# A change to a kernel

A Trainium2 kernel in raw Bass. Each change is traced through the code before it is run; then its result is given, and at the end why.

## The inputs

From the reference program:

~~~python
D_MODEL = 1024
BATCH = 1
SEQ = 256
DEPTH = 1
DEC_BATCH = 8
DEC_SEQ = 4
PAST_LEN = 2048
PAGE_SIZE = 128
DN_HEADS = 4
DN_DK = 128
DN_DV = 128
DN_KEY = DN_HEADS * DN_DK
DN_VAL = DN_HEADS * DN_DV
DN_CONV = 4
DN_CONV_DIM = 2 * DN_KEY + DN_VAL
DN_CHUNK = 64
SSM_INNER = D_MODEL
SSM_HEADDIM = 64
SSM_HEADS = SSM_INNER // SSM_HEADDIM
SSM_GROUPS = 2
SSM_STATE = 128
SSM_CONV = 4
SSM_CONV_DIM = SSM_INNER + 2 * SSM_GROUPS * SSM_STATE
SSM_CHUNK = 64
MOE_GROUPS = 4
MOE_PER_GROUP = 8
MOE_EXPERTS = MOE_GROUPS * MOE_PER_GROUP
MOE_TOPK = 2
MOE_FF = D_MODEL // 4
EPS = 1e-6
IN_SIZES = (DN_CONV_DIM, DN_VAL, DN_HEADS, DN_HEADS,
            SSM_CONV_DIM, SSM_INNER, SSM_HEADS,
            D_MODEL, D_MODEL)
D_IN_PROJ = sum(IN_SIZES)
kernel_name = 'hybrid_gdn_ssd_hmoe_adaln_step'
~~~

The reference program's inputs, by name, type and shape:

~~~text
x_prompt: float32 [1, 256, 1024]
x_sample: float32 [8, 4, 1024]
c_prompt: float32 [1, 1024]
c_sample: float32 [8, 1024]
state_dn_conv: float32 [1, 8, 3, 1536]
state_dn_rec: float32 [1, 8, 4, 128, 128]
state_ssm_conv: float32 [1, 8, 3, 1536]
state_ssm_rec: float32 [1, 8, 16, 64, 128]
w_ada: float32 [1, 1024, 6144]
b_ada: float32 [1, 6144]
norm_mix_w: float32 [1, 1024]
w_in: float32 [1, 1024, 6680]
dn_conv_w: float32 [1, 4, 1536]
dn_A_log: float32 [1, 4]
dn_dt_bias: float32 [1, 4]
dn_norm_w: float32 [1, 128]
w_dn_out: float32 [1, 512, 1024]
ssm_conv_w: float32 [1, 4, 1536]
ssm_conv_b: float32 [1, 1536]
ssm_A_log: float32 [1, 16]
ssm_dt_bias: float32 [1, 16]
ssm_D: float32 [1, 16]
ssm_norm_w: float32 [1, 1024]
w_ssm_out: float32 [1, 1024, 1024]
w_out: float32 [1, 1024, 1024]
norm_ffn_w: float32 [1, 1024]
w_group_router: float32 [1, 1024, 4]
b_group_router: float32 [1, 4]
w_expert_router: float32 [1, 1024, 32]
b_expert_router: float32 [1, 32]
w_exp_gate: float32 [1, 32, 1024, 256]
w_exp_up: float32 [1, 32, 1024, 256]
w_exp_down: float32 [1, 32, 256, 1024]
w_ada_final: float32 [1024, 2048]
b_ada_final: float32 [2048]
final_norm_w: float32 [1024]
~~~

## The kernel

This version passes the check below. Parts that the changes do not touch are left out, as marked.

~~~python
from contextlib import ExitStack
import concourse.bass as bass
from concourse import mybir
F32 = mybir.dt.float32
I32 = mybir.dt.int32
ALU = mybir.AluOpType
ACT = mybir.ActivationFunctionType
AX = mybir.AxisListType
P = 128
D = 1024
KT = D // P
SEQ = 256
NB, NT = 8, 4
SMP = NB * NT
TOK = SEQ + SMP
TILES = [(0, P), (P, P), (SEQ, SMP)]
HF = P // 2
ORDER = [2, 0, 1]
NC = 1 + NB
# ... lines 20 to 22 left out
HD = 64
NG = DH + SH
QKV = 1536
NQ = QKV // P
NU = 2 * NQ
# ... lines 28 to 32 left out
ADA_N = 512
WN = 256
E = 32
EG, EPG = 4, 8
FF = 256
FT = FF // P
PAIRS = 2 * TOK
# ... lines 40 to 46 stand in the diff
C_Z, C_A, C_B, C_XBC, C_DT, C_GATE = 1536, 2048, 2052, 2056, 4616, 4632
RUNS = [(4, 0), (5, C_XBC)]
NP = 36
# ... lines 50 to 56 left out
def hybrid_step(nc, T, O):
    ctx = ExitStack()
    with ctx:
        def sb(name, shape, dt=F32):
            return ctx.enter_context(nc.sbuf_tensor(name, shape, dt))
        sems = {}
        def S(name):
            if name not in sems:
                sems[name] = ctx.enter_context(nc.semaphore(name))
            return sems[name]
        ident = sb("ident", [P, P])
        ones = sb("ones", [P, P])
        tri = sb("tri", [P, P])
# ... lines 70 to 76 left out
        level = sb("level", [P, 7, P])
# ... lines 78 to 81 left out
        xT = sb("xT", [P, KT, TOK])
# ... lines 83 to 90 left out
        wsm = sb("wsm", [P, KT, 24])
        MIX = 30600
        NA = MIX + (NU + ZT) * TOK
        arena = sb("arena", [P, NA])
        def carve(at, *shape, parts=P):
            n = 1
            for d in shape:
                n *= d
            assert at + n <= NA, (at, shape)
            ap = arena[0:parts, at:at + n]
            if len(shape) == 2:
                ap = ap.rearrange("p (a b) -> p a b", b=shape[1])
            if len(shape) == 3:
                ap = ap.rearrange("p (a b c) -> p a b c", b=shape[1], c=shape[2])
            return ap, at + n
        CO, at = carve(MIX, NU, TOK)
        ZC, at = carve(at, ZT, TOK)
        at = 0
        ada_ring, w_ring = [], []
        for _ in range(2):
            v, at = carve(at, KT, ADA_N)
            ada_ring.append(v)
        for _ in range(2):
            v, at = carve(at, KT, WN)
            w_ring.append(v)
        cst, _ = carve(KT * ADA_N, NU, P, parts=27)
        U, at = carve(at, NU, ROW)
        cv_at = at
        cv, at = carve(at, NQ, CROW)
# ... lines 120 to 123 left out
        HN_AT = MIX - KT * TOK
        c_tok, _ = carve(HN_AT, D, parts=NC)
        HN, _ = carve(HN_AT, KT, TOK)
        sq, q = carve(at, KT, TOK)
        c_new, _ = carve(q, NU, 27)
        x_tok, at = carve(at, 3, D)
        assert at <= HN_AT
        at = 0
        Sin, at = carve(at, DH, NB, P)
        gate_ring = [carve(at + i * KT * P, KT, P)[0] for i in range(4)]
        Hs, at = carve(at, 4, NB, P)
        Hs_g = (Hs, carve(0, 4, NB, P)[0])
        HsT, at = carve(at, NB, 4 * P)
        hT_out, _ = carve(at, KT, P)
        D2, at = carve(at, 8, P)
        YI, _ = carve(at, 2, 512)
        EB, at = carve(at, 8, P)
        Qd, at = carve(at, DH, P)
        CBd, _ = carve(at, 8, P)
        Lt, at = carve(at, DH, P)
        Mk, at = carve(at, DH, P)
        CE, _ = carve(at, 8, P)
        CE_s, _ = carve(at, NB, SMP)
        Y, at = carve(at, DH, P)
        Yt, at = carve(at, DH, P)
        Wt, at = carve(at, DH, P)
        kTok, at = carve(at, DH, P)
        vTok, at = carve(at, DH, P)
        Yt_c, Y_c, Mk_c, L_c = (m[:, :, c:c + HF] for m in (Yt, Mk) for c in (0, HF))
        R, at = carve(at, DH, P)
        xdt, at = carve(at, 8, HD)
        xw, at = carve(at, 8, HD)
        vnew, at = carve(at, DH, P)
        kd, at = carve(at, DH, P)
        qe, at = carve(at, DH, P)
        Vm, at = carve(at, DH, 2, P)
        Bm, _ = carve(at, 2, P)
        gu_at = at + 2 * P
        GU, _ = carve(gu_at, NG + DH, SMP, parts=SMP)
        at += NB * P
        Bt, at = carve(at, P)
        rs, at = carve(at, DH, P)
        sqm, at = carve(at, DH, P)
        Km, at = carve(at, NB, DH, SMP)
# ... lines 168 to 170 left out
        Rs, _ = carve(at - NB * DH * SMP, DH, P)
        o_s, _ = carve(at - NB * DH * SMP, DH, SMP)
        Sd, at = carve(at, DH, P)
        hT, at = carve(at, SH, HD)
        assert at <= HN_AT
        w_dn, _ = carve(DH * D, DH, D)
        w_so = [carve((k if k < DH else k + DH) * D, D)[0] for k in range(KT)]
        w_o, at = carve(3 * DH * D + 2 * 8 * P, KT, D)
        merged, at = carve(at, KT, TOK)
# ... lines 180 to 232 stand in the diff
        sp = sb("sp", [P, 3, NG])
        t1 = sb("t1", [P, 3, NG])
        t2 = sb("t2", [P, 3, NG])
# ... lines 236 to 238 left out
        dte = sb("dte", [P, 3, NG])
        beta = sb("beta", [P, 3, DH])
        nbeta = sb("nbeta", [P, 3, DH])
# ... lines 242 to 247 stand in the diff
            k = -(-n * width // 512)
            v = ps[0:parts, i:i + k, :].rearrange("p a (h c) -> p (a h) c", c=width)
            return v[:, 0:n, 0:cols]
        SSD_S = ((0, 3, 0, 1, 4, 5, 7, (0, 0)), (CBd, CE, R))
        SSD_P = ((3, 3, P, 4, 6, 4, 6, (0, 3)), (CBd2, CE2, Rs))
        GB = 7
        DN_S, DN_P = (4, 5, 6), (2, 1, 0)
# ... lines 255 to 261 stand in the diff
            wg_, wu_ = (T[n][0].rearrange("e (p k) f -> p e k f", p=P) for n in ("w_exp_gate", "w_exp_up"))
            wd_ = T["w_exp_down"][0].rearrange("e (k p) f -> p e k f", p=P)
            def expert(idx, s, end=None):
                wgu, wd = ex[s]
                if end is not None:
                    e.wait_ge(S("gu_mm"), end)
                for dst, src in ((wgu[:, 0:KT, :], wg_), (wgu[:, KT:2 * KT, :], wu_), (wd, wd_)):
                    if end is not None and src is wd_:
                        e.wait_ge(S("down_mm"), end)
                    load(dst, src[:, bass.ds(idx, 1)].rearrange("p e k f -> p (e k) f"), f"ex_ld{s}")
            def next_expert(idx, s):
                end = e.value_load(tab[0:1, 1, bass.ds(idx - ESLOT, 1)], min_val=1, max_val=MAXWIN)
                expert(idx, s, end)
            e.wait_ge(S("ssm_mm"), KT)
            expert(0, 0)
            expert(1, 1)
            e.wait_ge(S("merged"), KT)
            expert(2, 2)
            expert(3, 3)
# ... lines 281 to 286 stand in the diff
                    next_expert(e.snap(i * ESLOT + s, min_val=0, max_val=E - 1), s)
            for idx in range(E // ESLOT * ESLOT, E):
                next_expert(idx, idx % ESLOT)
            for t, (o, p) in enumerate(TILES):
                e.wait_ge(S("o_tok"), 2 * t + 2)
                if t < 2:
                    store(O["y_p"][0, o:o + p, :], o_tok[0:p, t, :])
                else:
                    store(O["y_s"].rearrange("b t d -> (b t) d"), o_tok[0:p, t, :])
# ... lines 296 to 300 left out
        def tail_pool(e, link):
            g = nc.gpsimd
            e.wait_ge(S("y_out"), 6)
            e.wait_ge(S("o_out"), 3)
            e.wait_ge(S("x2"), KT)
# ... lines 306 to 326 stand in the diff
            e.wait_ge(S("ht_out"), 2)
            for m in range(KT):
# ... lines 329 to 337 left out
                l.then_inc(S("ssm_mm"), 1)
            e.wait_ge(S("wo_ld"), 16)
# ... lines 340 to 346 stand in the diff
                if m >= 2:
                    e.wait_ge(S("x2"), m - 1)
                    mean_square(2, m - 2)
                for k in range(KT):
                    l = mm(ps[:, 4 + m % 2, 0:TOK], w_o[:, k, m * P:(m + 1) * P], merged[:, k, :], start=(k == 0), stop=(k == KT - 1))
# ... lines 352 to 390 stand in the diff
                e.wait_ge(S("pt"), n + 1)
                for j in range(2):
                    for m in range(4):
                        r = slice(CW * m, CW * (m + 1))
                        mm(ps[:, m, j * SEQ:(j + 1) * SEQ], y_row[r, j * P:(j + 1) * P], PT[r, 0:SEQ], start=False, stop=last and j == 1)
                for m in range(4):
                    r = slice(CW * m, CW * (m + 1))
# ... lines 398 to 418 stand in the diff
                gate_up = wgu.rearrange("p (g k) f -> p g k f", g=2)
                with e.Fori(first, end) as c:
                    e.wait_ge(S("xwin"), c + 1)
                    for k in range(KT):
                        for q in range(4):
                            f = P * (q % 2) + HF * (q // 2)
                            at = (k % 2) * P + (k // 2) * CW
                            l = mm(ps[CW * q:CW * (q + 1), 5, 0:P].rearrange("p (g f) -> p g f", g=2), xwin[:, at:at + CW],
                                   gate_up[:, :, k, f:f + HF], start=(k == 0), stop=(k == KT - 1))
                    l.then_inc(S("gu_mm"), 1)
                    combined(c)
                    e.wait_ge(S("h_row"), c + 1)
# ... lines 431 to 444 stand in the diff
                    e.wait_ge(S(f"ex_ld{s}"), i * 48 + (48 + (64 if s < 4 else 0)))
# ... lines 446 to 462 stand in the diff
                mean_square(3, k, 6)
            e.wait_ge(S("y_fin"), 1)
            e.wait_ge(S("x_mod"), 3 * KT)
            for t, (o, p) in enumerate(TILES):
                for half in range(2):
# ... lines 468 to 471 left out
        def tail_act(e, inverse_root, prompt_modulated):
# ... lines 473 to 478 left out
            for k in range(KT):
                e.wait_ge(S("x2"), k + 1)
                act(H2[:, k, :], xT[:, k, :], ACT.Square).then_inc(S("sq"), 1)
            e.wait_ge(S("ms_mm"), 2)
            inverse_root(rstd[:], ps[:, 0, 0:TOK], D, "root")
            prompt_modulated(H2, SHIFT2, 2)
            for t, (o, p) in enumerate(TILES):
# ... lines 486 to 518 stand in the diff
            for t, (o, p) in enumerate(TILES):
                for half in range(2):
                    i = 2 * t + half
                    e.wait_ge(S("ot_mm"), i + 1)
                    act(o_tok[0:p, t, half * 512:(half + 1) * 512], ps[0:p, 2 + i, :], ACT.Copy).then_inc(S("o_tok"), 1)
        def tail_dve(e, link, norm_scale, modulated, samples_modulated):
            v = nc.vector
            tt, ts, stt = v.tensor_tensor, v.tensor_scalar, v.scalar_tensor_tensor
# ... lines 527 to 535 left out
            def gated_add(m, src, gate, sem):
# ... lines 537 to 542 left out
                tt(xT[:, m, SEQ:TOK], xT[:, m, SEQ:TOK], mtmp[:, 0, 0:SMP], ALU.add).then_inc(S(sem), 1)
# ... lines 544 to 548 left out
            e.wait_ge(S("root"), 2)
            modulated(H2)
# ... lines 551 to 561 stand in the diff
                link(v.tensor_reduce(out=maximum, in_=src, op=ALU.max, axis=AX.X))
                link(tt(out, src, maximum.unsqueeze(2).broadcast_to([P, 3, n]), ALU.is_equal))
                for t in range(3):
                    l = stt(out[:, t, :], out[:, t, :], -float(2 * E), iota[:, 0:n], ALU.mult, ALU.add)
# ... lines 566 to 573 left out
            link(tt(em4, em4, r_g.unsqueeze(3).broadcast_to([P, 3, EG, EPG]), ALU.add))
            first_of(r_o1, r_em, r_m[:, 1, :], E)
            link(stt(r_em, r_o1, 2 * NEG, r_em, ALU.mult, ALU.add))
            first_of(r_o2, r_em, r_m[:, 2, :], E)
            link(tt(r_m[:, 6, :], r_m[:, 2, :], r_m[:, 1, :], ALU.subtract))
# ... lines 579 to 584 stand in the diff
            link(v.tensor_reduce(out=r_m[:, 3, :], in_=r_g2, op=ALU.add, axis=AX.X))
            link(stt(r_m[:, 3, :], r_m[:, 6, :], 1.0, r_m[:, 3, :], ALU.add, ALU.mult))
# ... lines 587 to 593 stand in the diff
            link(stt(r_q, iota[:, 1:9].unsqueeze(1).broadcast_to([P, E, 8]), float(CW),
                     r_n[:, 0, :].unsqueeze(2).broadcast_to([P, E, 8]), ALU.mult, ALU.is_lt))
            link(v.tensor_reduce(out=r_n[:, 2, :], in_=r_q, op=ALU.add, axis=AX.X))
            link(v.tensor_tensor_scan(out=r_n[:, 3, :], data0=r_c, data1=r_n[:, 2, :], initial=0.0, op0=ALU.mult, op1=ALU.add))
            link(tt(r_n[:, 3, :], r_n[:, 3, :], iota[:, 0:E], ALU.add))
# ... lines 599 to 605 stand in the diff
                link(v.tensor_reduce(out=r_m[:, at_, :], in_=oh, op=ALU.add, axis=AX.X))
            pos = r_m[:, 7:9, :].rearrange("p c t -> p (c t)")
# ... lines 608 to 626 stand in the diff
                tt(h_row[:], h_row[:], ps[:, 5, HF:P], ALU.mult).then_inc(S("h_row"), 1)
                e.wait_ge(S("comb_mm"), c + 2)
                ts(PT, iota[:, 0:TOK], slot_tab[:, 0, bass.ds(c, 1)], slot_tab[:, 1, bass.ds(c, 1)], ALU.is_equal,
                   ALU.mult).then_inc(S("pt"), 1)
# ... lines 631 to 637 stand in the diff
            for k in range(3):
                prompt_add(k)
# ... lines 640 to 654 left out
            e.wait_ge(S("root"), 3)
            modulated(y_fin)
            samples_modulated(y_fin, SHIFT_F, 3)
            e.nop().then_inc(S("y_fin"), 1)
        @block.sync
        def _(e):
            def load(dst, src, s):
                e.dma_start(dst, src).then_inc(S(s), 16)
            stores = [0]
            def store(dst, src):
                e.dma_start(dst, src).then_inc(S("stored"), 16)
                stores[0] += 1
# ... lines 667 to 737 left out
            e.wait_ge(S("stored"), 64)
# ... lines 739 to 745 left out
            e.wait_ge(S("stored"), 16 * stores[0])
# ... lines 747 to 765 left out
            e.wait_ge(S("sd_new"), 2)
            store(O["dn_rec_p"][0, 0].rearrange("h k v -> k h v"), Sd)
# ... lines 768 to 774 stand in the diff
            n = [0]
            def link(ins):
                n[0] += 1
                ins.then_inc(S("pool_chain"), 1)
                e.wait_ge(S("pool_chain"), n[0])
# ... lines 780 to 826 left out
            e.nop().then_inc(S("consts"), 1)
# ... lines 828 to 832 left out
            e.nop().then_inc(S("c_new"), 1)
# ... lines 834 to 838 left out
            g.tensor_tensor(out=GU[:, NG:, :], in0=beta[0:SMP, 2, :].unsqueeze(2).broadcast_to([SMP, DH, SMP]),
                            in1=ident[0:SMP, 0:SMP].unsqueeze(1).broadcast_to([SMP, DH, SMP]), op=ALU.mult).then_inc(S("sum_rows"), 1)
# ... lines 841 to 845 left out
            e.nop().then_inc(S("km"), 1)
            e.wait_ge(S("vnew"), 1)
            for h in range(DH):
                link(g.tensor_tensor(out=Vm[:, h], in0=vnew[:, h:h + 1, :].broadcast_to([P, 2, P]),
                                     in1=pair[:].unsqueeze(2).broadcast_to([P, 2, P]), op=ALU.mult))
                e.nop().then_inc(S("vm"), 1)
            for h in range(2):
# ... lines 853 to 857 left out
                e.nop().then_inc(S("bm"), 1)
                e.wait_ge(S("hst_mm"), 8 * (h + 1))
                for j in range(4):
                    link(g.tensor_tensor(out=Hs_g[h][:, j], in0=Hs_g[h][:, j],
                                         in1=drep[:, 4 * h + j, 0:NB].unsqueeze(2).broadcast_to([P, NB, P]), op=ALU.mult))
                    e.nop().then_inc(S("hs_decayed"), 1)
            tail_pool(e, link)
        @block.tensor
        def _(e):
            mm, tr = nc.tensor.matmul, nc.tensor.transpose
# ... lines 868 to 880 left out
            tr(ps[:, 0, 128:128 + B_ROWS], tabB, ident[0:B_ROWS, 0:B_ROWS]).then_inc(S("first_mm"), 1)
# ... lines 882 to 887 left out
            def ada_transposed(slot, bank):
                tr(ps[:, bank, P:2 * P], mod_rows[:, slot, :], ident[:, :]).then_inc(S("mod_mm"), 1)
            e.wait_ge(S("cT"), 1)
            for i in range(2):
# ... lines 892 to 898 left out
                if i == 0:
                    e.wait_ge(S("x_ld"), 48)
                    for k in range(KT):
                        if k >= 4:
                            e.wait_ge(S("xT"), k - 3)
# ... lines 904 to 906 left out
            e.wait_ge(S("sq"), 1)
# ... lines 908 to 912 left out
            e.wait_ge(S("xT"), 8)
# ... lines 914 to 952 left out
            for m in range(2 * DH):
                if m >= 2:
                    e.wait_ge(S("qk_ln"), m - 1)
                mm(ps[:, m % 2, 0:TOK], ones[:, :], sq[:, m, :], start=True, stop=True).then_inc(S("qk_mm"), 1)
# ... lines 957 to 965 left out
            mm(ps[0:SH, 7, 0:NB], G[0:SMP, 2, DH:NG], seq_of[:], start=True, stop=True).then_inc(S("sums_mm"), 1)
# ... lines 967 to 1051 left out
            def o_squares(n, t, bank):
                p = TILES[t][1]
                e.wait_ge(S("o_sq"), n + 1)
                mm(heads(bank, DH, p), ones[:, :], sqm[:, :, 0:p], start=True, stop=True).then_inc(S("o_ms"), 1)
# ... lines 1056 to 1074 left out
            for n, t in enumerate(ORDER):
# ... lines 1076 to 1086 left out
                if t == 2:
                    e.wait_ge(S("sum_rows"), 1)
                    mm(heads(0, DH, p), ones[0:p, :], GU[:, 0:DH, :], start=True, stop=True).then_inc(S("dn_sums"), 1)
# ... lines 1090 to 1138 left out
                else:
                    blocks = [(h, slice(HF * b, HF * (b + 1))) for h in range(DH) for b in range(2)]
                    def half(bank, h, rows):
# ... lines 1142 to 1249 left out
        def _(e):
            act = nc.scalar.activation
            n_ = [0]
            def link(ins):
                n_[0] += 1
                ins.then_inc(S("act_chain"), 1)
                e.wait_ge(S("act_chain"), n_[0])
            e.wait_ge(S("c_ld"), 32)
            act(c_tok, c_tok, ACT.Silu).then_inc(S("c_silu"), 1)
            for k in range(KT):
                e.wait_ge(S("x_mm"), k + 1)
                act(xT[:, k, :], ps[:, k % 4 + 2, 0:TOK], ACT.Copy).then_inc(S("xT"), 1)
            e.wait_ge(S("xT"), KT)
            e.wait_ge(S("x_mm"), KT)
            act(sq, xT[:], ACT.Square).then_inc(S("sq"), 1)
# ... lines 1265 to 1281 left out
            def evac(i, kind, blocks=1, before=3):
                for m in range(4):
                    if m == 2:
                        for a in range(blocks):
                            e.wait_ge(S("ada_mm"), i * blocks + (before + a + 1))
                            act(mod_rows[:, a, :], ps[:, 6 + a, 0:P], ACT.Copy).then_inc(S("mod_row"), 1)
                    e.wait_ge(S("proj_mm"), i * 4 + (m + 1))
                    src = ps[:, 2 + m, 0:TOK]
                    if kind[0] == "u":
# ... lines 1291 to 1293 left out
                        act(dst[:, SROW:ROW].rearrange("p (b t) -> p b t", t=STEP)[:, :, HALO:STEP],
                            src[:, SEQ:TOK].rearrange("p (b t) -> p b t", t=NT), ACT.Copy).then_inc(S("proj_read"), 1)
                    else:
                        dst = ZC[:, bass.ds(i * 4 + (m + kind[1]), 1), :].rearrange("p a n -> p (a n)")
                        act(dst, src, kind[0]).then_inc(S("proj_read"), 1)
            def mod_evac(i, blocks=1, before=3):
                for a in range(blocks):
                    e.wait_ge(S("mod_mm"), i * blocks + (before + a + 1))
                    act(modT[:, bass.ds(i * 4 + (32 if a else 12), 4), :],
                        ps[:, 6 + a, P:2 * P].rearrange("p (m c) -> p m c", c=CPAD)[:, :, 0:NC], ACT.Copy).then_inc(S("mod_read"), 1)
            def conv_silu(first, bias):
                for m in range(NQ):
                    e.wait_ge(S("cv"), first + m + 1)
# ... lines 1307 to 1326 left out
            act(sq, CO[:, 0:2 * DH, :], ACT.Square).then_inc(S("qk_sq"), 1)
# ... lines 1328 to 1330 left out
            for m in range(2 * DH):
                e.wait_ge(S("qk_mm"), m + 1)
                act(sq[:, m, :], ps[:, m % 2, 0:TOK], ACT.Ln, bias=eps_c[:]).then_inc(S("qk_ln"), 1)
            e.wait_ge(S("qk_ln"), 2 * DH)
            act(sq, sq, ACT.Exp, scale=-0.5).then_inc(S("qk_root"), 1)
# ... lines 1336 to 1345 left out
            act(EL2[:].rearrange("p a b -> p (a b)"), ps[:, 1, 0:NG * NB], ACT.Exp).then_inc(S("sums"), 1)
            for i in range(NU // 4):
                e.wait_ge(S("cstate_mm"), i + 1)
                act(cst[:, 4 * i:4 * i + 4, :].rearrange("p a b -> p (a b)"), ps[0:27, i % 2, :], ACT.Copy).then_inc(S("cstate"), 1)
# ... lines 1350 to 1354 left out
            def ssd_decays(n, t, g):
# ... lines 1356 to 1358 left out
                if t == 2:
                    for b in range(NB):
                        e.wait_ge(S("hst_mm"), 8 * g + b + 1)
                        act(HsT[:, b, :], ps[:, 5 + b % 2, :], ACT.Copy).then_inc(S("hst"), 1)
                    e.wait_ge(S("inter_mm"), g + 2)
                    act(YI, ps[:, 6:8, :], ACT.Copy).then_inc(S("inter"), 1)
            def ssd_norm(n, t, g):
# ... lines 1366 to 1368 left out
                act(sqm[:, :, 0:p], R_[:, :, 0:p], ACT.Square).then_inc(S("y_sq"), 1)
# ... lines 1370 to 1373 left out
            def gates(first, end):
                for j in range(first, end):
                    e.wait_ge(S("gate_mm"), j + 1)
                    act(ZC[:, 12 + j, :], ps[:, GB, 0:TOK], ACT.Copy).then_inc(S("gate_read"), 1)
            lv = 0
            for n, t in enumerate(ORDER):
# ... lines 1380 to 1391 left out
                if t == 2:
                    act(Yt[0:p, :, 0:p], heads(0, DH, p, p), ACT.Copy).then_inc(S("yt"), 1)
                    e.wait_ge(S("w_mm"), 1)
                    act(Wt[0:p, :, 0:p], heads(1, DH, p, p), ACT.Copy).then_inc(S("w"), 1)
                    lv += 1
                else:
                    act(Yt_c, heads(0, DH, HF, P, HF), ACT.Copy).then_inc(S("yt"), 1)
                    for l in range(1, 7):
                        e.wait_ge(S("w_mm"), lv + 1)
                        r = slice(0 if l < 6 else HF, P)
                        act(Wt[r, :, 0:HF], ps[r, 1, 0:DH * HF].rearrange("p (h c) -> p h c", c=HF), ACT.Copy).then_inc(S("w"), 1)
# ... lines 1403 to 1416 left out
                act(vnew, heads(0, DH, P), ACT.Copy).then_inc(S("vnew"), 1)
# ... lines 1418 to 1421 left out
                if t == 2:
                    e.wait_ge(S("inter_mm"), 1)
                    act(YI, ps[:, 6:8, :], ACT.Copy).then_inc(S("inter"), 1)
                    e.wait_ge(S("o_sum"), 1)
                    act(sqm[:, :, 0:p], o_s, ACT.Square).then_inc(S("o_sq"), 1)
                else:
                    e.wait_ge(S("o_mm"), n + 1)
                    act(sqm[:, :, 0:p], heads(bo, DH, p), ACT.Square).then_inc(S("o_sq"), 1)
# ... lines 1430 to 1442 left out
            for i in range(2):
                e.wait_ge(S("ht_mm"), i + 1)
                act(hT_out[:, 4 * i:4 * i + 4, :].rearrange("p a b -> p (a b)"), ps[:, 2 + i, :], ACT.Copy).then_inc(S("ht_out"), 1)
            tail_act(e, inverse_root, prompt_modulated)
        @block.vector
        def _(e):
            v = nc.vector
            tt, ts, stt = v.tensor_tensor, v.tensor_scalar, v.scalar_tensor_tensor
            n_ = [0]
            def link(ins):
                n_[0] += 1
                ins.then_inc(S("dve_chain"), 1)
                e.wait_ge(S("dve_chain"), n_[0])
# ... lines 1456 to 1461 left out
            e.nop().then_inc(S("col"), 1)
# ... lines 1463 to 1477 left out
            def modulated(out):
                for k in range(KT):
                    tt(out[:, k, :], xT[:, k, :], rstd[:], ALU.mult).then_inc(S("x_scaled"), 1)
# ... lines 1481 to 1487 left out
            e.wait_ge(S("root"), 1)
            modulated(HN)
            samples_modulated(HN, SHIFT1, 1)
            e.nop().then_inc(S("hn"), 1)
# ... lines 1492 to 1511 left out
            e.nop().then_inc(S("gsm_arg"), 1)
# ... lines 1513 to 1521 left out
            e.nop().then_inc(S("gates"), 1)
            e.wait_ge(S("consts"), 2)
            tt(GM[:], G[0:SMP, 2, :].unsqueeze(2).broadcast_to([SMP, NG, NB]),
               seq_of[:].unsqueeze(1).broadcast_to([SMP, NG, NB]), ALU.mult).then_inc(S("gates"), 1)
            for first, conv in ((0, colA[:, A_CONV:A_CONV + 48]), (NQ, colB[:, B_CONV:B_CONV + 48])):
                for m in range(NQ):
                    tile = first + m
                    e.wait_ge(S("proj_read"), tile + 1 + (4 if first else 0))
# ... lines 1530 to 1541 left out
            e.nop().then_inc(S("qk_normed"), 1)
# ... lines 1543 to 1551 left out
            e.nop().then_inc(S("dte_arg"), 1)
# ... lines 1553 to 1557 left out
            e.nop().then_inc(S("drep"), 1)
# ... lines 1559 to 1590 left out
            def ssd_y(n, t, g):
# ... lines 1592 to 1598 left out
                if t == 2:
                    for a in range(2):
                        half = slice(HD * a, HD * (a + 1))
# ... lines 1602 to 1630 left out
            for n, t in enumerate(ORDER):
# ... lines 1632 to 1665 left out
                e.nop().then_inc(S("y0"), 1)
# ... lines 1667 to 1680 left out
                e.nop().then_inc(S("r"), 1)
                for l_ in range(1, 7 if t != 2 else 2):
# ... lines 1683 to 1689 left out
                    if t == 2:
                        tt(Y[0:p, :, 0:p], Y[0:p, :, 0:p], heads(2, DH, p, p), ALU.subtract).then_inc(S("y_up"), 1)
                    elif l_ < 6:
# ... lines 1693 to 1695 left out
                        e.nop().then_inc(S("y_up"), 1)
                    else:
                        ts(Y[lo, :, hi], heads(2, DH, HF, P, HF)[lo], -1.0, None, ALU.mult).then_inc(S("y_up"), 1)
# ... lines 1699 to 1715 left out
                if t == 2:
# ... lines 1717 to 1726 left out
                    e.nop().then_inc(S("o_sum"), 1)
# ... lines 1728 to 1744 left out
                e.nop().then_inc(S("o_out"), 1)
# ... lines 1746 to 1775 left out
~~~

## The check

Each version is built for the chip and then run in the instruction-level simulator with its race detector on. The run must end, and the outputs must be finite and agree with the reference within bounds. A version can fail by a data race, a semaphore race, a deadlock, NaN or inf, wrong values, a read of memory that it has not written, or a refusal by the build. The simulator fills memory that was never written with NaN and refuses most reads of bytes that still belong to an earlier tile. The race detector takes semaphore waits and drains, with what follows from them, as order. Queue order serves between TensorE's matmuls and transposes, except in the row-tile case below; on another engine it does not order a compute instruction's write after an earlier compute instruction's read, whatever the distance. It also counts as data races, when nothing orders them, two engines on one PSUM bank and 32-partition quadrant, reads included; two matmuls from different row tiles of one tiling mode into one bank and quadrant; and two Pool instructions in which different Q7 cores both read or both write the same 16 partitions, the cores being counted from each operand's start partition. A wait on an engine's compute instruction covers its earlier compute instructions. Most reads of SBUF or PSUM bytes last written under another tensor's name are refused, padding included.

## Change 1, to the kernel above

~~~diff
--- before.py
+++ after.py
@@ -40,7 +40,7 @@
 CW = 32
 NWIN = 52
 MAXWIN = E + PAIRS // CW
-ESLOT = 6
+ESLOT = 7
 EXW = 3 * D * FF // P
 EPS = 1e-6
 NEG = -1.0e30
@@ -180,53 +180,56 @@
         assert at <= MIX
         w_o_at = 3 * DH * D + 2 * 8 * P
         mtmp, q = carve(3 * DH * D + 8 * P, 2, TOK)
-        LG, q = carve(q, 3, EG + E)
-        iota, q = carve(q, TOK)
-        assert q <= w_o_at
+        assert q <= w_o_at - 120
         xg, q = carve(3 * DH * D, 2 * P)
+        xg2, q = carve(q, 2 * P)
         xwin, q = carve(q, 2 * P)
         y_row, q = carve(q, 2 * P)
         assert q <= 3 * DH * D + 8 * P
         ex = []
-        for at in (0, EXW, MIX, MIX + EXW, w_o_at, w_o_at + EXW):
+        ex_at = w_o_at - 120
+        h2_at = MIX + 2 * EXW
+        for at in (0, EXW, MIX, MIX + EXW, ex_at, ex_at + EXW, ex_at + 2 * EXW):
             wgu, at = carve(at, 2 * KT, FF)
-            wd, at = carve(at, FT, D)
+            wd, _ = carve(at if len(ex) < 6 else h2_at, FT, D)
             ex.append((wgu, wd))
-        h2_tok, q = carve(w_o_at + 2 * EXW, 3, D)
+        assert at <= MIX
+        h2_tok, q = carve(ex_at + 2 * EXW, 3, D)
+        assert q <= MIX
+        H2, q = carve(h2_at, KT, TOK)
+        lg_row, q = carve(q, TOK, parts=EG + E)
+        q = h2_at
+        r_eq, q = carve(q, 3, E)
+        r_sp, q = carve(q, 3, E)
+        r_n, q = carve(q, 4, E)
+        r_c, q = carve(q, E)
+        r_w, q = carve(q, 2, 6)
+        GE, q = carve(q, 6, NWIN + 1)
+        r_q, _ = carve(q, E, 8)
         A6, q = carve(q, 6, NWIN)
         B6, q = carve(q, 6, CW)
-        pm6, q = carve(q, 6, CW)
-        pm, q = carve(q, 3, CW)
-        slot_tab, q = carve(q, 2, NWIN)
-        assert q <= MIX
-        H2, q = carve(MIX + 2 * EXW, KT, TOK)
-        lg_row, q = carve(q, TOK, parts=EG + E)
-        tid, q = carve(q, 2, 3)
-        q = MIX + 2 * EXW
-        r_em, q = carve(q, 3, E)
-        r_eq, q = carve(q, 3, E)
-        r_o1, q = carve(q, 3, E)
-        r_o2, q = carve(q, 3, E)
-        r_sp, q = carve(q, 3, E)
-        r_g, q = carve(q, 3, EG)
-        r_g2, q = carve(q, 3, EG)
-        r_m, q = carve(q, 10, 3)
-        r_n, q = carve(q, 4, E)
-        r_c, q = carve(q, E)
-        r_q, q = carve(q, E, 8)
-        r_w, q = carve(q, 2, 6)
-        GE, q = carve(q, 6, NWIN + 1)
-        AV, q = carve(q, 6, 2, NWIN)
-        assert q <= MIX + 2 * EXW + KT * TOK
-        y_fin, _ = carve(0, KT, TOK)
+        AV, q = carve(q, 2, 6, NWIN)
+        assert q <= h2_at + KT * TOK
+        y_fin, q = carve(0, KT, TOK)
+        sq3, q = carve(q, KT, TOK)
+        assert q <= EXW
         o_tok, _ = carve(EXW, 3, D)
+        h2_rows = nc.dram_tensor("h2_rows", [4 * TOK, 2 * P], F32, kind="Internal").ap()
         w_rt = sb("w_rt", [P, KT, EG + E])
         b_rt = sb("b_rt", [P, EG + E])
         valid = sb("valid", [P, 3])
         tab = sb("tab", [P, 3, E], I32)
         h_row = sb("h_row", [P, HF])
         hact = sb("hact", [P, HF])
-        PT = level[:].rearrange("p l n -> p (l n)")[:, 0:TOK]
+        late = level[:].rearrange("p l n -> p (l n)")
+        PT, iota = late[:, 0:TOK], late[:, TOK:2 * TOK]
+        LG = late[:, 2 * TOK:2 * TOK + 108].rearrange("p (t x) -> p t x", t=3)
+        slot_tab = late[:, 2 * TOK + 108:2 * TOK + 108 + 2 * NWIN].rearrange("p (a w) -> p a w", a=2)
+        tid = late[:, 800:806].rearrange("p (c t) -> p c t", c=2)
+        quarter = late[:, 806:807]
+        idx = sb("idx", [P, NWIN], I32)
+        idx_now = sb("idx_now", [P, 1], I32)
+        idx_seen = sb("idx_seen", [1, 1], I32)
         bias_row = sb("bias_row", [P, NG])
         alog_row = sb("alog_row", [P, NG])
         dcol = sb("dcol", [SH, NC])
@@ -242,6 +245,12 @@
         elast = sb("elast", [P, 2, NG])
         GM = sb("GM", [SMP, NG, NB])
         EL2 = sb("EL2", [P, NG, NB])
+        spare = (EL2[:].rearrange("p a b -> p (a b)"), wsm[:].rearrange("p a b -> p (a b)"))
+        def scratch(i, at, a, b):
+            return spare[i][:, at:at + a * b].rearrange("p (a b) -> p a b", a=a)
+        r_em, r_m = scratch(0, 0, 3, E), scratch(0, 3 * E, 10, 3)
+        r_g, r_g2 = scratch(0, 126, 3, EG), scratch(0, 138, 3, EG)
+        r_o1, r_o2 = scratch(1, 0, 3, E), scratch(1, 3 * E, 3, E)
         drep = sb("drep", [P, KT, NC])
         ps = ctx.enter_context(nc.psum_tensor("ps", [P, 8, 512], F32))
         def heads(i, n, cols, parts=P, width=P):
@@ -255,7 +264,7 @@
         wi = T["w_in"][0].rearrange("(k p) n -> p k n", p=P)
         block = ctx.enter_context(nc.Block())
         rec_stores = [0]
-        def tail_loads(e, load, store):
+        def tail_loads(e, load, store, stores):
             e.wait_ge(S("y_out"), 6)
             e.wait_ge(S("o_out"), 3)
             load(w_o, T["w_out"][0].rearrange("(k p) n -> p k n", p=P), "wo_ld")
@@ -281,6 +290,16 @@
             e.wait_ge(S("x2"), KT)
             expert(4, 4)
             expert(5, 5)
+            e.wait_ge(S("h2_tok"), 6)
+            for t, (o, p) in enumerate(TILES):
+                store(h2_rows[4 * o:4 * (o + p), :].rearrange("(p q) n -> p (q n)", q=4), h2_tok[0:p, t, :])
+            rec_stores.append(stores[0])
+            e.wait_ge(S("stored"), 16 * rec_stores[1])
+            wgu, wd = ex[6]
+            load(wgu[:, 0:KT, :], wg_[:, 6], "ex_ld6")
+            load(wgu[:, KT:2 * KT, :], wu_[:, 6], "ex_ld6")
+            e.wait_ge(S("count_mm"), 3)
+            load(wd, wd_[:, 6], "ex_ld6")
             e.wait_ge(S("tab"), 1)
             with e.Fori(1, E // ESLOT) as i:
                 for s in range(ESLOT):
@@ -306,21 +325,26 @@
             link(g.iota(iota, pattern=[[1, TOK]], base=0, channel_multiplier=0, allow_small_or_imprecise_dtypes=True))
             link(g.iota(tid, pattern=[[0, 2], [P, 3]], base=0, channel_multiplier=1, allow_small_or_imprecise_dtypes=True))
             link(g.memset(LG, 0.0))
+            for q in range(4):
+                link(g.memset(quarter[CW * q:CW * (q + 1)], float(q)))
             e.nop().then_inc(S("iota"), 1)
             e.wait_ge(S("stored"), 16 * rec_stores[0])
             g.memset(y_row, 0.0).then_inc(S("y_row"), 1)
             g.memset(PT, 0.0).then_inc(S("pt"), 1)
-            def picked(n):
-                g.tensor_tensor(out=pm6, in0=B6, in1=A6[:, :, bass.ds(n, 1)].broadcast_to([P, 6, CW]), op=ALU.mult).then_inc(S("pm6"), 1)
-                e.wait_ge(S("pm6"), n + 1)
-                g.tensor_tensor(out=pm, in0=pm6[:, 0:3, :], in1=pm6[:, 3:6, :], op=ALU.add).then_inc(S("pm"), 1)
-            e.wait_ge(S("placed"), 1)
-            picked(0)
+            def gathered(rows):
+                g.indirect_dma_start(xg, None, h2_rows, bass.IndirectOffsetOnAxis(rows, 0)).then_inc(S("xg_ld"), 16)
+            e.wait_ge(S("stored"), 16 * rec_stores[1])
+            e.wait_ge(S("idx"), 1)
+            gathered(idx[:, 0:1])
+            e.wait_ge(S("xg"), 1)
+            gathered(idx[:, 1:2])
             chunks = e.value_load(tab[0:1, 1, E - 1:E], min_val=1, max_val=MAXWIN)
             with e.Fori(0, chunks) as c:
-                e.wait_ge(S("pick_mm"), c + 1)
-                e.wait_ge(S("pm"), c + 1)
-                picked(c + 1)
+                e.wait_ge(S("xg"), c + 2)
+                g.tensor_copy(out=idx_now[:], in_=idx[:, bass.ds(c + 2, 1)]).then_inc(S("idx"), 1)
+                e.wait_ge(S("idx"), c + 2)
+                g.tensor_tensor(out=idx_seen[:], in0=idx[0:1, 0:1], in1=idx[0:1, 0:1], op=ALU.add)
+                gathered(idx_now[:])
         def tail_pe(e):
             mm, tr = nc.tensor.matmul, nc.tensor.transpose
             e.wait_ge(S("wso_ld"), 16 * KT)
@@ -340,7 +364,7 @@
             e.wait_ge(S("merged"), KT)
             def mean_square(n, k, bank=0):
                 e.wait_ge(S("sq"), 1 + KT * (n - 2) + k + 1)
-                l = mm(ps[:, bank, 0:TOK], ones[:, :], H2[:, k, :], start=(k == 0), stop=(k == KT - 1))
+                l = mm(ps[:, bank, 0:TOK], ones[:, :], (H2 if n == 2 else sq3)[:, k, :], start=(k == 0), stop=(k == KT - 1))
                 if k == KT - 1:
                     l.then_inc(S("ms_mm"), 1)
             for m in range(KT):
@@ -352,39 +376,42 @@
                 l.then_inc(S("wo_mm"), 1)
             mean_square(2, KT - 2)
             mean_square(2, KT - 1)
+            e.wait_ge(S("y_row"), 1)
+            for m in (1, 2, 3, 4, 0):
+                n = 4 * P if m < 4 else 2 * P
+                if m == 0:
+                    e.wait_ge(S("root"), 2)
+                l = mm(ps[:, m, 0:n], y_row[0:SMP, 0:P], xT[0:SMP, :, :].rearrange("p k n -> p (k n)")[:, 0:n], start=True, stop=False)
+            l.then_inc(S("comb_mm"), 1)
             e.wait_ge(S("h2"), 1)
             e.wait_ge(S("x_mod"), 2 * KT)
             for k in range(KT):
-                l = mm(ps[0:EG + E, 1, 0:TOK], w_rt[:, k, :], H2[:, k, :], start=(k == 0), stop=(k == KT - 1))
+                l = mm(ps[0:EG + E, 5, 0:TOK], w_rt[:, k, :], H2[:, k, :], start=(k == 0), stop=(k == KT - 1))
             l.then_inc(S("rt_mm"), 1)
             for t, (o, p) in enumerate(TILES):
                 for half in range(2):
+                    if t:
+                        e.wait_ge(S("h2_tok"), 2 * t + half - 1)
                     for k in range(4):
-                        l = tr(ps[0:p, 2 + 2 * t + half if t < 2 else 6 + half, k * P:(k + 1) * P], H2[:, 4 * half + k, o:o + p], ident[:, :])
+                        l = tr(ps[0:p, 6 + half, k * P:(k + 1) * P], H2[:, 4 * half + k, o:o + p], ident[:, :])
                     l.then_inc(S("h2t_mm"), 1)
-            e.wait_ge(S("lg_row"), 1)
-            for t, (o, p) in enumerate(TILES):
-                l = tr(ps[0:p, 0, t * 36:(t + 1) * 36], lg_row[:, o:o + p], ident[0:EG + E, 0:EG + E])
-            l.then_inc(S("rt_mm"), 1)
+                if t == 0:
+                    e.wait_ge(S("lg_row"), 1)
+                    for u, (o_, p_) in enumerate(TILES):
+                        l = tr(ps[0:p_, 5, u * 36:(u + 1) * 36], lg_row[:, o_:o_ + p_], ident[0:EG + E, 0:EG + E])
+                    l.then_inc(S("rt_mm"), 1)
             e.wait_ge(S("routed"), 2)
             for t in range(3):
                 for u in range(t):
-                    mm(ps[:, 0, t * E:(t + 1) * E], ones[:, :], r_eq[:, u, :], start=(u == 0), stop=False)
-                mm(ps[:, 0, t * E:(t + 1) * E], tri[:, :], r_eq[:, t, :], start=(t == 0), stop=True)
+                    mm(ps[:, 5, t * E:(t + 1) * E], ones[:, :], r_eq[:, u, :], start=(u == 0), stop=False)
+                mm(ps[:, 5, t * E:(t + 1) * E], tri[:, :], r_eq[:, t, :], start=(t == 0), stop=True)
             for t in range(3):
-                l = mm(ps[:, 0, 3 * E:4 * E], ones[:, :], r_eq[:, t, :], start=(t == 0), stop=(t == 2))
+                l = mm(ps[:, 5, 3 * E:4 * E], ones[:, :], r_eq[:, t, :], start=(t == 0), stop=(t == 2))
             l.then_inc(S("count_mm"), 1)
-            def picked_rows(n):
-                e.wait_ge(S("pm"), n + 1)
-                for t, (o, p) in enumerate(TILES):
-                    for q in range(4):
-                        l = mm(ps[CW * q:CW * (q + 1), 6, 0:2 * P], pm[0:p, t, :], h2_tok[0:p, t, 2 * P * q:2 * P * (q + 1)],
-                               start=(t == 0), stop=(t == 2))
-                l.then_inc(S("pick_mm"), 1)
             def picked_transposed(n):
                 e.wait_ge(S("xg"), n + 1)
                 for j in range(2):
-                    l = tr(ps[:, 5, (2 + j) * P:(3 + j) * P], xg[:, j * P:(j + 1) * P], ident[:, :])
+                    l = tr(ps[:, 5, (2 + j) * P:(3 + j) * P], xg2[:, j * P:(j + 1) * P], ident[:, :])
                 l.then_inc(S("xt_mm"), 1)
             def combined(n, last=False):
                 e.wait_ge(S("y_row"), n + 1)
@@ -398,21 +425,14 @@
                     l = mm(ps[r, 4, 0:2 * P], PT[r, SEQ:TOK], y_row[r, :], start=False, stop=last)
                 l.then_inc(S("comb_mm"), 1)
             e.wait_ge(S("h2_tok"), 6)
-            picked_rows(0)
-            e.wait_ge(S("placed"), 2)
-            for i in range(6):
-                p = TILES[i % 3][1]
-                for q in range(4):
-                    l = mm(ps[CW * q:CW * (q + 1), 7, 0:2 * NWIN], B6[0:p, i, :], AV[0:p, i].rearrange("p a w -> p (a w)"),
-                           start=(i == 0), stop=(i == 5))
-            l.then_inc(S("count_mm"), 1)
-            e.wait_ge(S("y_row"), 1)
-            for m in range(5):
-                n = 4 * P if m < 4 else 2 * P
-                l = mm(ps[:, m, 0:n], y_row[0:SMP, 0:P], h2_tok[0:SMP, 0, 0:n], start=True, stop=False)
-            l.then_inc(S("comb_mm"), 1)
+            for a in range(2):
+                e.wait_ge(S("placed"), a + 1)
+                for i in range(6):
+                    p = TILES[i % 3][1]
+                    for q in range(4):
+                        l = mm(ps[CW * q:CW * (q + 1), 6 + a, 0:NWIN], B6[0:p, i, :], AV[0:p, a, i, :], start=(i == 0), stop=(i == 5))
+                l.then_inc(S("count_mm"), 1)
             picked_transposed(0)
-            e.wait_ge(S("placed"), 3)
             e.wait_ge(S("comb_mm"), 1)
             def windows(first, end, s):
                 wgu, wd = ex[s]
@@ -431,14 +451,13 @@
                     for r in (slice(0, HF), slice(HF, P)):
                         l = mm(ps[r, 7, 2 * P:2 * P + HF], h_row[:], ident[:, r], start=True, stop=True)
                     l.then_inc(S("h_mm"), 1)
-                    picked_rows(c + 1)
+                    picked_transposed(c + 1)
                     e.wait_ge(S("hact"), c + 1)
                     for a in range(FT):
                         for m in range(4):
                             l = mm(ps[CW * m:CW * (m + 1), 7, 0:2 * P], hact[:, a * CW:(a + 1) * CW], wd[:, a, 2 * P * m:2 * P * (m + 1)],
                                    start=(a == 0), stop=(a == FT - 1))
                     l.then_inc(S("down_mm"), 1)
-                    picked_transposed(c + 1)
             with e.Fori(0, E // ESLOT) as i:
                 first = e.value_load(tab[0:1, 0, bass.ds(i * ESLOT, 1)], min_val=0, max_val=MAXWIN)
                 for s in range(ESLOT):
@@ -446,17 +465,18 @@
                     end = e.value_load(tab[0:1, 1, bass.ds(i * ESLOT + s, 1)], min_val=1, max_val=MAXWIN)
                     windows(first, end, s)
                     first = end
-            first = e.value_load(tab[0:1, 0, E - 2:E - 1], min_val=0, max_val=MAXWIN)
-            for s in range(E % ESLOT):
+            rest = E % ESLOT
+            first = e.value_load(tab[0:1, 0, E - rest:E - rest + 1], min_val=0, max_val=MAXWIN)
+            for s in range(rest):
                 e.wait_ge(S(f"ex_ld{s}"), E // ESLOT * 48 + 48 + 64)
-                end = e.value_load(tab[0:1, 1, E - 2 + s:E - 1 + s], min_val=1, max_val=MAXWIN)
+                end = e.value_load(tab[0:1, 1, E - rest + s:E - rest + s + 1], min_val=1, max_val=MAXWIN)
                 windows(first, end, s)
                 first = end
             combined(end, last=True)
             e.wait_ge(S("xwin"), end + 1)
             e.wait_ge(S("y_row"), end + 2)
             for j in range(2):
-                l = tr(ps[:, 5, j * P:(j + 1) * P], xg[:, j * P:(j + 1) * P], ident[:, :])
+                l = tr(ps[:, 5, j * P:(j + 1) * P], y_row[:, j * P:(j + 1) * P], ident[:, :])
             l.then_inc(S("xt_mm"), 1)
             for k in range(KT):
                 e.wait_ge(S("x3"), k + 1)
@@ -486,33 +506,34 @@
                 for half in range(2):
                     e.wait_ge(S("h2t_mm"), 2 * t + half + 1)
                     act(h2_tok[0:p, t, :].rearrange("q (k r) -> q r k", k=KT)[:, half * HF:(half + 1) * HF, :],
-                        ps[0:p, 2 + 2 * t + half if t < 2 else 6 + half, :].rearrange("q (r k) -> q r k", k=KT),
+                        ps[0:p, 6 + half, :].rearrange("q (r k) -> q r k", k=KT),
                         ACT.Copy).then_inc(S("h2_tok"), 1)
             e.wait_ge(S("routed"), 1)
             act(r_g2, r_g2, ACT.Exp)
             act(r_m[:, 6, :], r_m[:, 6, :], ACT.Exp).then_inc(S("r_exp"), 1)
-            def picked_copied(n):
-                e.wait_ge(S("pick_mm"), n + 1)
-                act(xg, ps[:, 6, 0:2 * P], ACT.Copy).then_inc(S("xg"), 1)
+            def rows_copied(n):
+                e.wait_ge(S("xg_ld"), n * 16 + 16)
+                act(xg2, xg, ACT.Copy).then_inc(S("xg"), 1)
             def window_copied(n):
                 e.wait_ge(S("xt_mm"), n + 1)
                 act(xwin, ps[:, 5, 2 * P:4 * P], ACT.Copy).then_inc(S("xwin"), 1)
             act(h_row[:, 0:1], eps_c[:], ACT.Silu)
             e.wait_ge(S("stored"), 16 * rec_stores[0])
-            picked_copied(0)
+            rows_copied(0)
             window_copied(0)
+            rows_copied(1)
             e.wait_ge(S("tab"), 1)
             chunks = e.value_load(tab[0:1, 1, E - 1:E], min_val=1, max_val=MAXWIN)
             with e.Fori(0, chunks) as c:
                 e.wait_ge(S("gu_mm"), c + 1)
                 act(h_row[:], ps[:, 5, 0:HF], ACT.Silu).then_inc(S("h_silu"), 1)
-                picked_copied(c + 1)
                 e.wait_ge(S("h_mm"), c + 1)
                 act(hact[:], ps[:, 7, 2 * P:2 * P + HF], ACT.Copy).then_inc(S("hact"), 1)
                 window_copied(c + 1)
+                rows_copied(c + 2)
             for k in range(KT):
                 e.wait_ge(S("x3"), k + 1)
-                act(H2[:, k, :], xT[:, k, :], ACT.Square).then_inc(S("sq"), 1)
+                act(sq3[:, k, :], xT[:, k, :], ACT.Square).then_inc(S("sq"), 1)
             e.wait_ge(S("ms_mm"), 3)
             inverse_root(rstd[:], ps[:, 6, 0:TOK], D, "root")
             prompt_modulated(y_fin, SHIFT_F, 3)
@@ -551,11 +572,11 @@
             samples_modulated(H2, SHIFT2, 2)
             e.nop().then_inc(S("h2"), 1)
             e.wait_ge(S("rt_mm"), 1)
-            v.tensor_copy(lg_row, ps[0:EG + E, 1, 0:TOK]).then_inc(S("lg_row"), 1)
+            v.tensor_copy(lg_row, ps[0:EG + E, 5, 0:TOK]).then_inc(S("lg_row"), 1)
             e.wait_ge(S("rt_mm"), 2)
             e.wait_ge(S("iota"), 1)
             for t, (o, p) in enumerate(TILES):
-                l = tt(LG[0:p, t, :], ps[0:p, 0, t * 36:(t + 1) * 36], b_rt[0:p, :], ALU.add)
+                l = tt(LG[0:p, t, :], ps[0:p, 5, t * 36:(t + 1) * 36], b_rt[0:p, :], ALU.add)
             link(l)
             gl, el = LG[:, :, 0:EG], LG[:, :, EG:EG + E]
             def first_of(out, src, maximum, n):
@@ -579,6 +600,7 @@
             e.nop().then_inc(S("routed"), 1)
             for oh in (r_o1, r_o2):
                 link(tt(oh, oh, valid[:].unsqueeze(2).broadcast_to([P, 3, E]), ALU.mult))
+            e.wait_ge(S("h2t_mm"), 6)
             link(tt(r_eq, r_o1, r_o2, ALU.add))
             e.nop().then_inc(S("routed"), 1)
             e.wait_ge(S("r_exp"), 1)
@@ -587,7 +609,7 @@
             link(v.reciprocal(r_m[:, 4, :], r_m[:, 3, :]))
             link(tt(r_m[:, 5, :], r_m[:, 4, :], r_m[:, 6, :], ALU.mult))
             e.wait_ge(S("count_mm"), 1)
-            link(v.tensor_copy(r_n[:, 0, :], ps[:, 0, 3 * E:4 * E]))
+            link(v.tensor_copy(r_n[:, 0, :], ps[:, 5, 3 * E:4 * E]))
             link(v.memset(r_c, 1.0))
             link(v.tensor_tensor_scan(out=r_n[:, 1, :], data0=r_c, data1=r_n[:, 0, :], initial=0.0, op0=ALU.mult, op1=ALU.add))
             link(tt(r_n[:, 1, :], r_n[:, 1, :], r_n[:, 0, :], ALU.subtract))
@@ -599,7 +621,7 @@
             link(tt(r_n[:, 1, :], r_n[:, 3, :], r_n[:, 2, :], ALU.subtract))
             v.tensor_copy(tab[:, 0, :], r_n[:, 1, :])
             ts(tab[:, 1, :], r_n[:, 3, :], 1.0, None, ALU.add).then_inc(S("tab"), 1)
-            link(stt(r_sp, r_n[:, 1:2, :].broadcast_to([P, 3, E]), float(CW), ps[:, 0, 0:3 * E].rearrange("p (t x) -> p t x", t=3),
+            link(stt(r_sp, r_n[:, 1:2, :].broadcast_to([P, 3, E]), float(CW), ps[:, 5, 0:3 * E].rearrange("p (t x) -> p t x", t=3),
                      ALU.mult, ALU.add))
             for oh, at_ in ((r_o1, 7), (r_o2, 8)):
                 link(tt(oh, oh, r_sp, ALU.mult))
@@ -608,19 +630,20 @@
             link(ts(pos, pos, -1.0, None, ALU.add))
             link(stt(GE, iota[:, 0:NWIN + 1].unsqueeze(1).broadcast_to([P, 6, NWIN + 1]), float(CW),
                      pos.unsqueeze(2).broadcast_to([P, 6, NWIN + 1]), ALU.mult, ALU.is_le))
-            tt(A6, GE[:, :, 0:NWIN], GE[:, :, 1:NWIN + 1], ALU.subtract)
+            link(tt(A6, GE[:, :, 0:NWIN], GE[:, :, 1:NWIN + 1], ALU.subtract))
+            tt(AV[:, 0], A6, tid.rearrange("p c t -> p (c t)").unsqueeze(2).broadcast_to([P, 6, NWIN]), ALU.mult)
             link(v.tensor_reduce(out=r_w[:, 0, :], in_=GE[:, :, 1:NWIN + 1], op=ALU.add, axis=AX.X))
             link(stt(r_w[:, 1, :], r_w[:, 0, :], -float(CW), pos, ALU.mult, ALU.add))
             link(tt(B6, iota[:, 0:CW].unsqueeze(1).broadcast_to([P, 6, CW]), r_w[:, 1, :].unsqueeze(2).broadcast_to([P, 6, CW]),
                     ALU.is_equal))
             e.nop().then_inc(S("placed"), 1)
-            for a, val in enumerate((tid, r_m[:, 4:6, :])):
-                l = tt(AV[:, :, a, :], A6, val.rearrange("p c t -> p (c t)").unsqueeze(2).broadcast_to([P, 6, NWIN]), ALU.mult)
-            link(l)
-            e.nop().then_inc(S("placed"), 1)
+            tt(AV[:, 1], A6, r_m[:, 4:6, :].rearrange("p c t -> p (c t)").unsqueeze(2).broadcast_to([P, 6, NWIN]),
+               ALU.mult).then_inc(S("placed"), 1)
             e.wait_ge(S("count_mm"), 2)
-            link(v.tensor_copy(slot_tab.rearrange("p a w -> p (a w)"), ps[:, 7, 0:2 * NWIN]))
-            e.nop().then_inc(S("placed"), 1)
+            ts(idx[:], ps[:, 6, 0:NWIN], 4.0, quarter, ALU.mult, ALU.add).then_inc(S("idx"), 1)
+            v.tensor_copy(slot_tab[:, 0, :], ps[:, 6, 0:NWIN])
+            e.wait_ge(S("count_mm"), 3)
+            link(v.tensor_copy(slot_tab[:, 1, :], ps[:, 7, 0:NWIN]))
             chunks = e.value_load(tab[0:1, 1, E - 1:E], min_val=1, max_val=MAXWIN)
             with e.Fori(0, chunks) as c:
                 e.wait_ge(S("h_silu"), c + 1)
@@ -631,7 +654,7 @@
                 e.wait_ge(S("down_mm"), c + 1)
                 v.tensor_copy(y_row, ps[:, 7, 0:2 * P]).then_inc(S("y_row"), 1)
             e.wait_ge(S("comb_mm"), chunks + 2)
-            v.tensor_copy(xg, ps[:, 4, 0:2 * P]).then_inc(S("y_row"), 1)
+            v.tensor_copy(y_row, ps[:, 4, 0:2 * P]).then_inc(S("y_row"), 1)
             def prompt_add(k):
                 return stt(xT[:, k, 0:SEQ], ps[:, k // 2, (k % 2) * SEQ:(k % 2 + 1) * SEQ], modT[:, GATE2 + k, 0:1], xT[:, k, 0:SEQ],
                            ALU.mult, ALU.add)
@@ -768,7 +791,7 @@
             e.wait_ge(S("ht_out"), 2)
             store(O["ssm_rec_p"][0, 0].rearrange("(j a) p n -> (a p) j n", a=2), hT_out)
             rec_stores[0] = stores[0]
-            tail_loads(e, load, store)
+            tail_loads(e, load, store, stores)
             e.wait_ge(S("stored"), 16 * stores[0])
         @block.gpsimd
         def _(e):
~~~

### Trace

Step 1. Hunks in order.
- ESLOT goes from 6 to 7.
- The arena is re-carved: xg2 is new, slot 4 starts at w_o_at-120, slot 6 is added, sq3 is new, and AV is reordered. iota, LG, slot_tab and tid move into `level`; quarter (also in `level`), h2_rows (DRAM), idx, idx_now and idx_seen are new.
- r_em, r_m, r_g, r_g2 go into EL2, and r_o1, r_o2 into wsm.
- Sync: three stores to h2_rows, rec_stores[1], slot 6 loads.
- Pool: quarter memsets; indirect gathers replace `picked`.
- PE: zero matmuls move earlier, router and counts go to bank 5, h2 transposes to banks 6/7, tables to banks 6 and 7; picked_rows goes.
- ACT: rows_copied replaces picked_copied. DVE: new banks, idx, and y_row in place of xg at the end.

Step 2. Space.
- EXW = 6144, w_o_at = 14336, ex_at = 14216. Slot 4 is 14216–20360, slot 5 ends at 26504, and slot 6 wgu (4096) ends at 30600 = MIX, so `assert at <= MIX` holds exactly.
- h2_tok is 26504–29576. mtmp ends at 13888, below 14216. xg, xg2, xwin and y_row fill 12288–13312, which meets their assert exactly.
- wd of slot 6 is 42888–44936. AV ends at 44698, under the 45192 limit, and lg_row lies above that.
- `level` has 896 columns; slot_tab ends at 788, tid at 806, quarter at 807. EL2 has 160 and 150 are used; wsm has 192 and all are used. Everything fits.

Step 3. Slot 6 against its neighbours.
- Does its wgu load overwrite h2_tok while it is still read? The only readers left are the three stores, and `e.wait_ge(S("stored"), 16 * rec_stores[1])` stands before the loads.
- wd lands on r_eq…AV. `e.wait_ge(S("count_mm"), 3)` follows PE's reads of B6 and AV, and PE had waited `placed` 2, which covers DVE's earlier reads of GE, r_w and r_n. Pool no longer reads A6 or B6.
- H2 is overwritten first by r_eq, after `e.wait_ge(S("h2t_mm"), 6)`. These hold.

Step 4. Expert loop. 32//7 = 4 trips and rest = 4.
- Sync reloads i = 1..3, experts 7–27, then 28–31 into slots 0–3.
- PE waits for slot 6 at i=0: 48, which is three loads of 16; at i=3: 192. The remainder starts at tab[0,28] and waits 4*48+48+64 for s = 0..3, all with the extra 64. The counts agree.

Step 5. Gather values.
- h2_rows has 1152 rows of 256. Token t, quarter q is row 4t+q, by `rearrange("(p q) n -> p (q n)", q=4)`.
- idx = 4*tid + quarter, and quarter is q on partitions 32q..32q+31. Tables come from `B6[0:p, i, :]` by AV, replicated over the four column groups, so idx[32q+j] = 4*token_j+q. Empty places give rows 0–3. The maximum is 4*287+3 = 1151.
- Columns reach chunks+1 ≤ 51, within 52. DVE output from fp32 to int32 in SBUF with one immediate and one [P,1] scalar is legal. Quarter is written before `iota`, which DVE awaits.

Step 6. Gather loop.
- Pool: gather 0 after idx 1, gather 1 after xg 1. Trip c=0 waits xg 2, copies column 2, waits idx 2, then issues gather 2. The last trip issues gather chunks+1.
- ACT: rows_copied(0), window_copied(0), rows_copied(1), then per trip window_copied(c+1), rows_copied(c+2), the last being chunks+1. That matches the gathers.
- Is xg overwritten early? Gather n waits xg ≥ n, so copy n-1 is done. xg2: copy c+2 follows xt_mm ≥ c+2, so the transpose of c+1 is done. idx_now is rewritten after xg c+3, so the gather using it has landed.
- idx_seen is written again each trip, but the wait on that trip's tensor_copy covers the earlier add. idx gets DVE's increment first, and Pool's only after it. No wait can be met by a different mix.

Step 7. PE progress. In window c, picked_transposed(c+1) needs xg ≥ c+2, produced by ACT in the prior trip or the prologue. ACT's hact follows h_mm, issued before it. ACT's window_copied(c+1) needs xt_mm c+2, issued before PE waits hact. No cycle appears.

Step 8. PSUM.
- Zero matmuls: banks 1–4 after y_row 1 and after mean_square(2,7), whose sq wait implies x2 = 8, freeing bank 4; bank 0 after root 2. Readers of banks 1–3 from earlier phases are partly left out; ht_out 2 and merged KT are awaited. The rhs xT is finite and y_row is zero. Nothing writes banks 0–4 again until `combined`, behind `comb_mm` 1.
- Bank 5: router, DVE copy, transposes after lg_row, LG add, counts after routed 2, DVE reads before placed 2, picked_transposed after it. In a window it is rewritten after h_row c+1, which follows ACT's and DVE's reads; gu waits xwin.
- Banks 6/7: t=1 waits h2_tok 1 and 2, t=2 waits 3 and 4; tables wait 6. DVE's bank 7 copy precedes h_row 1, hence h_mm. The late transpose of y_row waits y_row end+2.

Step 9. Late writes. sq3 (2304–4608) lies in slot 0 and is written after x3, so after the last comb_mm. DVE's last y_row write waits comb_mm chunks+2, past PE's last read. LG, iota and tid replace `level` behind o_out 3 and x2. Readers of `level` and EL2 are left out.

Step 10. Semaphore `stored`. Pool and ACT wait 16*rec_stores[0], and three new h2_rows stores may now be in flight on the same semaphore. Could they fill an unfinished hT_out store's share? The Trainium skill on DMA says two DMAs sharing one semaphore can satisfy a count early. No printed line on the path to h2_tok 6 waits for the record stores.
One fact weighs against a fault. With DH=4, NB=8, SMP=32, Km ends at 25728, so Sd starts between 25728 and 26760; the old slot 5 load or old h2_tok write already fell on Sd after its store. The passing version therefore has either an unprinted wait for the stores or queue order that serves here. The printed lines do not settle it, so it stays the open risk.

Step 11. Weighing. Spaces, counts, banks and the gather handshake close. The riskiest new access is the gather into xg with its reused idx_now, closed by `e.wait_ge(S("xg"), c + 2)`. The one remaining doubt is the shared `stored` count, a semaphore race if nothing earlier orders it. The forecast is a pass, with that reservation.

Verdict before the run: it passes the check (chance of passing: 62 in 100).

### Result

The version passed the check.

## Why change 1 passed

A near version failed with a data race:

~~~text
RaceCondition: Single-core race (core 0)
WRITE(idx_now) without proper synchronization with prior op READ(idx_now) which is Pool instruction #118, but this WRITE is only synchronized with Pool instructions through #117.
Prior Instruction I-849 :  PL TensorTensor wait:S[idx]>=R[Pool_tmp_840] out=[dt.int32@idx_seen_set:[[1, 1], [1, 1]]] in=[dt.int32@idx_now_set:[[1, 1], [1, 1]], dt.int32@idx_now_set:[[1, 1], [1, 1]]] op=AluOpType.add 
Current Instruction I-843 :  PL TensorCopy out=[dt.int32@idx_now_set:[[1, 128], [1, 1]]] in=[dt.int32@idx_set:R[Pool_tmp_846][[52, 128], [1, 1]]]  update:S[idx]++1
~~~

From that version to this one:

~~~diff
--- before.py
+++ after.py
@@ -344,5 +344,5 @@
                 g.tensor_copy(out=idx_now[:], in_=idx[:, bass.ds(c + 2, 1)]).then_inc(S("idx"), 1)
                 e.wait_ge(S("idx"), c + 2)
-                g.tensor_tensor(out=idx_seen[:], in0=idx_now[0:1], in1=idx_now[0:1], op=ALU.add)
+                g.tensor_tensor(out=idx_seen[:], in0=idx[0:1, 0:1], in1=idx[0:1, 0:1], op=ALU.add)
                 gathered(idx_now[:])
         def tail_pe(e):
@@ -477,5 +477,5 @@
             e.wait_ge(S("y_row"), end + 2)
             for j in range(2):
-                l = tr(ps[:, 5, j * P:(j + 1) * P], xg2[:, j * P:(j + 1) * P], ident[:, :])
+                l = tr(ps[:, 5, j * P:(j + 1) * P], y_row[:, j * P:(j + 1) * P], ident[:, :])
             l.then_inc(S("xt_mm"), 1)
             for k in range(KT):
@@ -655,5 +655,5 @@
                 v.tensor_copy(y_row, ps[:, 7, 0:2 * P]).then_inc(S("y_row"), 1)
             e.wait_ge(S("comb_mm"), chunks + 2)
-            v.tensor_copy(xg2, ps[:, 4, 0:2 * P]).then_inc(S("y_row"), 1)
+            v.tensor_copy(y_row, ps[:, 4, 0:2 * P]).then_inc(S("y_row"), 1)
             def prompt_add(k):
                 return stt(xT[:, k, 0:SEQ], ps[:, k // 2, (k % 2) * SEQ:(k % 2 + 1) * SEQ], modT[:, GATE2 + k, 0:1], xT[:, k, 0:SEQ],
~~~

The easiest place to break is the reuse of `idx_now` in Pool's loop. Two kinds of reader could still hold the old value when the next trip's `tensor_copy` writes it.

The gather is covered. Trip c+1 first waits `xg` at c+3. ACT reaches that count in `rows_copied(c + 2)`, after `e.wait_ge(S("xg_ld"), n * 16 + 16)`, so the gather issued in trip c has landed.

The add is the other reader. In the near version it read `idx_now[0:1]` after the last awaited Pool instruction. The message names that pair: I-843, the `TensorCopy`, writes `idx_now` "only synchronized with Pool instructions through #117", while I-849, the `TensorTensor`, is #118. The check's rule decides it: on engines other than TensorE, queue order does not put a compute instruction's write after an earlier compute instruction's read. Here the add reads `idx[0:1, 0:1]`, which nothing rewrites in the loop. Its own repeated write of `idx_seen` is ordered by `e.wait_ge(S("idx"), c + 2)`, since a wait on an engine's compute instruction covers that engine's earlier compute instructions.

The other differing lines move the final copy from `xg2` to `y_row`. ACT's last `rows_copied` also writes `xg2`, with no printed order against that DVE copy, so a second race there is likely; the message does not name it (not run).

On a chip. No chip run of this version is shown, and a pass in the simulator leaves that open.

The trace in hindsight. The forecast was right. Step 6 decided it: it closes the gather's hold on `idx_now` and the repeated write of `idx_seen`, but never says that the add reads `idx` rather than `idx_now`, the operand on which the reported race turns.

Step 10 is false: "No printed line on the path to h2_tok 6 waits for the record stores". PE's moved `e.wait_ge(S("y_row"), 1)` precedes the h2 transposes, and Pool raises `y_row` only after `e.wait_ge(S("stored"), 16 * rec_stores[0])`. The `h2_rows` stores therefore start after the record stores have landed, so "The printed lines do not settle it" is false too.

Steps 8 and 9 rest partly on left-out readers of PSUM, `level` and `EL2`; the pass settles those for the checker only.

To carry over. When a loop rewrites a small index buffer that a gather reads, check every reader of it, including a helper instruction issued after the last awaited one, for a wait before the next write. For a shared store semaphore, follow waits through other engines before calling the order unprinted.
